# A change to a kernel

A Trainium2 kernel in raw Bass. Each change is traced through the code before it is run; then its result is given, and at the end why.

## The inputs

From the reference program:

~~~python
D_MODEL = 1024
BATCH = 1
SEQ = 512
DEPTH = 1
HEAD_DIM = 64
DIFF_WIDTH = D_MODEL // 2
NSA_WIDTH = D_MODEL - DIFF_WIDTH
DIFF_HEADS = DIFF_WIDTH // (2 * HEAD_DIM)
DIFF_V_DIM = 2 * HEAD_DIM
NSA_HEADS = NSA_WIDTH // HEAD_DIM
NSA_KV_HEADS = 2
NSA_GROUP = NSA_HEADS // NSA_KV_HEADS
CMP_BLOCK = 32
CMP_STRIDE = 16
CMP_HIDDEN = 2 * HEAD_DIM
SLC_BLOCK = 64
SLC_TOP = 16
WINDOW = 512
Q_BLOCK = 128
N_GROUPS = 8
EXPERTS_PER_GROUP = 8
N_EXPERTS = N_GROUPS * EXPERTS_PER_GROUP
TOP_K = 2
D_EXPERT = D_MODEL // 2
MOE_BLOCK = 128
NEG = -1e30
FORCE_BONUS = 1e4
EPS = 1e-6
IN_SPLITS = (DIFF_HEADS * 2 * HEAD_DIM, DIFF_HEADS * 2 * HEAD_DIM, DIFF_HEADS * DIFF_V_DIM,
             NSA_HEADS * HEAD_DIM) + (NSA_KV_HEADS * HEAD_DIM,) * 6 + (3 * NSA_HEADS,)
IN_COLS = sum(IN_SPLITS)
kernel_name = 'hymba_diffattn_nsa_hiermoe_block'
_drawn_inputs = setup_inputs
def setup_inputs(seed: int = 0) -> dict:
    key = jax.random.key(seed)
    ks = jax.random.split(key, 32)
    f32 = jnp.float32
    L, D = DEPTH, D_MODEL
    def nrm(k, shape, scale):
        return jax.random.normal(k, shape, f32) * scale
    return {
        'x': nrm(ks[0], (BATCH, SEQ, D), 1.0),
        'c': nrm(ks[1], (BATCH, D), 1.0),
        'w_ada': nrm(ks[2], (L, D, 6 * D), 0.5 * D ** -0.5),
        'b_ada': nrm(ks[3], (L, 6 * D), 0.02),
        'g_pre_mix': 1.0 + nrm(ks[4], (L, D), 0.05),
        'g_post_mix': 1.0 + nrm(ks[5], (L, D), 0.05),
        'g_pre_ffn': 1.0 + nrm(ks[6], (L, D), 0.05),
        'g_post_ffn': 1.0 + nrm(ks[7], (L, D), 0.05),
        'w_in': nrm(ks[8], (L, D, IN_COLS), D ** -0.5),
        'lam_q1': nrm(ks[9], (L, HEAD_DIM), 0.1),
        'lam_k1': nrm(ks[10], (L, HEAD_DIM), 0.1),
        'lam_q2': nrm(ks[11], (L, HEAD_DIM), 0.1),
        'lam_k2': nrm(ks[12], (L, HEAD_DIM), 0.1),
        'g_subln': 1.0 + nrm(ks[13], (L, DIFF_V_DIM), 0.05),
        'cmp_pos_k': nrm(ks[14], (L, CMP_BLOCK, HEAD_DIM), 0.1),
        'cmp_pos_v': nrm(ks[15], (L, CMP_BLOCK, HEAD_DIM), 0.1),
        'cmp_w1_k': nrm(ks[16], (L, CMP_BLOCK * HEAD_DIM, CMP_HIDDEN), (CMP_BLOCK * HEAD_DIM) ** -0.5),
        'cmp_w1_v': nrm(ks[17], (L, CMP_BLOCK * HEAD_DIM, CMP_HIDDEN), (CMP_BLOCK * HEAD_DIM) ** -0.5),
        'cmp_w2_k': nrm(ks[18], (L, CMP_HIDDEN, HEAD_DIM), CMP_HIDDEN ** -0.5),
        'cmp_w2_v': nrm(ks[19], (L, CMP_HIDDEN, HEAD_DIM), CMP_HIDDEN ** -0.5),
        'w_out': nrm(ks[20], (L, D, D), D ** -0.5),
        'w_router_grp': nrm(ks[21], (L, D, N_GROUPS), D ** -0.5),
        'b_router_grp': nrm(ks[22], (L, N_GROUPS), 0.01),
        'w_router_exp': nrm(ks[23], (L, D, N_EXPERTS), D ** -0.5),
        'b_router_exp': nrm(ks[24], (L, N_EXPERTS), 0.01),
        'w_exp_gate': nrm(ks[25], (L, N_EXPERTS, D, D_EXPERT), D ** -0.5),
        'w_exp_up': nrm(ks[26], (L, N_EXPERTS, D, D_EXPERT), D ** -0.5),
        'w_exp_down': nrm(ks[27], (L, N_EXPERTS, D_EXPERT, D), D_EXPERT ** -0.5),
    }
def setup_inputs(seed=0):
    import zlib
    import numpy as np
    out = dict(_drawn_inputs(seed))
    spreads = {}
    factors = {'g_post_ffn': 4.106,
     'lam_q1': 6.487,
     'lam_k1': 4.659,
     'cmp_pos_k': 8.0,
     'b_router_exp': 2.929}
    for name, (base, spread) in spreads.items():
        noise = np.random.default_rng([zlib.crc32(name.encode()), seed]).standard_normal(out[name].shape)
        drawn = base * np.exp(spread * noise) if base else spread * noise
        out[name] = jnp.asarray(drawn.astype(out[name].dtype))
    for name, factor in factors.items():
        out[name] = (out[name] * factor).astype(out[name].dtype)
    return out
~~~

## The kernel

This version passes the check below. Parts that the changes do not touch are left out, as marked.

~~~python
from contextlib import ExitStack
import concourse.bass as bass
from concourse import mybir
F32 = mybir.dt.float32
I32 = mybir.dt.int32
ALU = mybir.AluOpType
ACT = mybir.ActivationFunctionType
AX = mybir.AxisListType.X
P = 128
D = 1024
SEQ = 512
DC = D // P
NT = SEQ // P
HD = 64
NJ = 4
# ... lines 16 to 23 left out
EPS = 1e-6
# ... lines 25 to 27 left out
NE = 64
# ... lines 29 to 46 left out
    for name, uses in STEP_USES:
        if not (last and name in ("DQ", "DK", "ADA0", "ADA1")):
            at[name] = u
            u += uses
    return at, u
USE, USES = first_uses(False)
LAST_USE, LAST_USES = first_uses(True)
PRE_USES = 20
ALL_USES = PRE_USES + (NJ - 1) * USES + LAST_USES
PRE_PROJ = 14
NBANK = 4
# ... lines 58 to 64 stand in the diff
def build(nc, x, c, w_ada, b_ada, g_pre_mix, g_post_mix, g_pre_ffn, g_post_ffn, w_in,
          lam_q1, lam_k1, lam_q2, lam_k2, g_subln, cmp_pos_k, cmp_pos_v, cmp_w1_k, cmp_w1_v,
          cmp_w2_k, cmp_w2_v, w_out, w_router_grp, b_router_grp, w_router_exp, b_router_exp,
          w_exp_gate, w_exp_up, w_exp_down, out):
    with ExitStack() as ctx:
        def sb(name, shape, dt=F32):
            return ctx.enter_context(nc.sbuf_tensor(name, shape, dt))
        def sem(name):
            return ctx.enter_context(nc.semaphore(name))
        exp_w = sb("exp_w", [P, 2, 3 * 4096])
        stream = sb("stream", [P, 2, 4096])
        ov = sb("ov", [P, 8, SEQ])
        mods = sb("mods", [P, NJ, D])
        modsf = mods[:, :, :].rearrange("p a b -> p (a b)")
        xs = sb("xs", [P, NT, D])
# ... lines 80 to 93 left out
        small = sb("small", [P, 512])
        bias_r = sb("bias_r", [P, NR])
        w_r = sb("w_r", [P, DC, NR])
        e1 = exp_w[:, 1, :]
        hT = e1[:, 0:4096].rearrange("p (c t) -> p c t", c=DC)
# ... lines 99 to 110 left out
        bc_rows = e1[:, 0:7 * D].rearrange("p (r n) -> p r n", r=7)
        w_kv = exp_w[:, 0, 4096:4096 + DC * N_KV].rearrange("p (c n) -> p c n", c=DC)
        ada_early = [exp_w[:, 0, 0:4096], stream[:, 0, :], stream[:, 1, :],
                     mods[:, :, :].rearrange("p a b -> p (a b)")]
        kslc = sb("kslc", [P, SEQ])
        kwin = sb("kwin", [P, SEQ])
        w_slot = stream[:, 0, :].rearrange("p (c n) -> p c n", c=DC)
        ada_slot = stream[:, 1, :].rearrange("p (c n) -> p c n", c=DC)
        wo = stream[:, :, :].rearrange("p a (c n) -> p (a c) n", c=4)
        cs = small[:, 0:8]
        craw = small[:, 8:16]
        cexp = small[:, 16:24]
        shc = small[:, 24:32]
        scc = small[:, 32:40]
        gpc = small[:, 40:48]
        bsh = small[:, 48:56]
        bsc = small[:, 56:64]
        ssq = small[:, 64:68]
        rstd = small[:, 68:72]
        slope = small[:, 72:75]
        qsc = small[:, 75:78]
        sl_r = small[:, 78:81]
        qs_r = small[:, 81:84]
        mx = small[:, 84:108].rearrange("p (m t) -> p m t", m=6)
        nmx = small[:, 108:132].rearrange("p (m t) -> p m t", m=6)
        lsum = small[:, 132:156].rearrange("p (m t) -> p m t", m=6)
        rl = small[:, 156:180].rearrange("p (m t) -> p m t", m=6)
        gcur = small[:, 180:204].rearrange("p (h b t) -> p h b t", h=2, b=3)
        cmx = small[:, 204:212]
        cl = small[:, 212:220]
        lam2 = small[:, 220:222]
        lame = small[:, 222:224]
        nlam = small[:, 224:225]
        gsub = small[:, 225:226]
        gsub2 = small[:, 227:228]
        lamd = small[:, 228:229]
        ssq2 = small[:, 232:240]
        rstd2 = small[:, 240:248]
# ... lines 149 to 154 stand in the diff
        key8 = small[:, 368:376]
        addr_f = small[:, 376:384]
        addr_i = sb("addr_i", [P, 8], I32)
        val_i = sb("val_i", [P, 8], I32)
        n_over = sb("n_over", [1, 1], I32)
        over_e = sb("over_e", [1, MAX_EXTRA + 1], I32)
        sidx = sb("sidx", [P, NCOL], I32)
        scol = sb("scol", [P, 2], I32)
        ovf = ov[:, :, :].rearrange("p a b -> p (a b)")
        hbuf = qdn[:, :, :].rearrange("p a b -> p (a b)")[:, 0:1536].rearrange("p (b n) -> p b n", b=2)
        sg = [hbuf[:, b, 0:256] for b in range(2)]
        hid = [hbuf[:, b, 256:512] for b in range(2)]
        hidT = [hbuf[:, b, 512:768] for b in range(2)]
        h2 = [ov[:, :, t * P:(t + 1) * P].rearrange("p c q -> p q c") for t in range(NT)]
# ... lines 169 to 171 left out
        h2T = [e1[:, (8 + b) * D:(9 + b) * D].rearrange("p (c t) -> p c t", c=DC) for b in range(2)]
        xT = [modsf[:, b * 512:(b + 1) * 512] for b in range(2)]
# ... lines 174 to 176 left out
        xg = qdn[:, 3, :]
        tmpx = ada_acc[:, :, :].rearrange("p a b -> p (a b)")
        sqj = qdn[:, 0:2, :]
        fsqj = tmpx
        ytok = [streamf[:, t * 2 * D:(t + 1) * 2 * D] for t in range(NT)]
# ... lines 182 to 205 left out
        ps = ctx.enter_context(nc.psum_tensor("ps", [P, 8, 512], F32))
        SB, TB, OD, ON = 0, 4, 6, 7
        y_d = nc.dram_tensor("y_d", (2 * 2 * SEQ, D // 2), F32, kind="Internal").ap()
        list_d = nc.dram_tensor("list_d", (CAP * NCOL, 1), I32, kind="Internal").ap()
        d_x, d_c, d_small, d_kv, d_w1 = sem("d_x"), sem("d_c"), sem("d_small"), sem("d_kv"), sem("d_w1")
        d_nv = sem("d_nv")
        d_ada0, d_ada3, d_win, d_ada = sem("d_ada0"), sem("d_ada3"), sem("d_win"), sem("d_ada")
        d_cols, d_wo, d_bc = sem("d_cols"), sem("d_wo"), sem("d_bc")
        d_gu = [sem("d_gu0"), sem("d_gu1"), sem("d_gu2")]
        d_wd = [sem("d_wd0"), sem("d_wd1")]
        k_ident, k_zero, k_const, k_router = sem("k_ident"), sem("k_zero"), sem("k_const"), sem("k_router")
        v_step, v_loop, p_step = sem("v_step"), sem("v_loop"), sem("p_step")
        cexp_ready, acc_ready, h_ready = sem("cexp_ready"), sem("acc_ready"), sem("h_ready")
        ssq_ready, ms_ready, rt_ready, rstd_ready, xn_ready = (
            sem("ssq_ready"), sem("ms_ready"), sem("rt_ready"), sem("rstd_ready"), sem("xn_ready"))
        cols_ready, gelu_ready, lam_ready, lame_ready, gexp_ready, loop_vars = (
            sem("cols_ready"), sem("gelu_ready"), sem("lam_ready"), sem("lame_ready"), sem("gexp_ready"),
            sem("loop_vars"))
        bank_full, bank_free = sem("bank_full"), sem("bank_free")
        tbank_full, tbank_free = sem("tbank_full"), sem("tbank_free")
        adacc_ready, neg_ready, exp_done, p_ready, values_done = (
            sem("adacc_ready"), sem("neg_ready"), sem("exp_done"), sem("p_ready"), sem("values_done"))
        cmp_sub, cmp_exp, sq_ready, subrt_ready, od_free, on_free = (
            sem("cmp_sub"), sem("cmp_exp"), sem("sq_ready"), sem("subrt_ready"), sem("od_free"), sem("on_free"))
        mods_ready, mix_full, mixsq, mixms, mixrt, x1_ready = (
            sem("mods_ready"), sem("mix_full"), sem("mixsq"), sem("mixms"), sem("mixrt"), sem("x1_ready"))
        x1sq, x1ms, x1rt, h2_ready, h2T_full, h2T_ready, rout_full, lg_ready = (
            sem("x1sq"), sem("x1ms"), sem("x1rt"), sem("h2_ready"), sem("h2T_full"),
            sem("h2T_ready"), sem("rout_full"), sem("lg_ready"))
        eg_in, eg_out, e2_in, e2_out, m_ready, rank_full = (
            sem("eg_in"), sem("eg_out"), sem("e2_in"), sem("e2_out"), sem("m_ready"), sem("rank_full"))
        lists_empty, lists_zeroed, lists_stored, lists_loaded, addr_ready, idx_ready, over_ready = (
            sem("lists_empty"), sem("lists_zeroed"), sem("lists_stored"), sem("lists_loaded"),
            sem("addr_ready"), sem("idx_ready"), sem("over_ready"))
        sel_ready, v_moe = sem("sel_ready"), sem("v_moe")
        y_out = [sem("y_out0"), sem("y_out1")]
        idx_cp, xg_full, xg_ready, xT_full, xT_ready, gu_done, sg_ready, hid_ready, hT_full, hidT_ready, d_done, y_ready = (
            sem("idx_cp"), sem("xg_full"), sem("xg_ready"), sem("xT_full"), sem("xT_ready"), sem("gu_done"),
            sem("sg_ready"), sem("hid_ready"), sem("hT_full"), sem("hidT_ready"), sem("d_done"), sem("y_ready"))
        scores_seen, copy_seen = sem("scores_seen"), sem("copy_seen")
        y_back = [sem(f"y_back{t}") for t in range(NT)]
        f_scaled = sem("f_scaled")
        y0_ready, f_ready, fsq, fms, frt, o_ready, stored = (
            sem("y0_ready"), sem("f_ready"), sem("fsq"), sem("fms"), sem("frt"), sem("o_ready"), sem("stored"))
        wg_v = w_exp_gate.rearrange("l e (p c) n -> (l e) p (c n)", p=P)
        wu_v = w_exp_up.rearrange("l e (p c) n -> (l e) p (c n)", p=P)
        wd_v = w_exp_down.rearrange("l e (h p j) n -> (l e h) p (j n)", h=2, p=P)
        gu_rooms = [exp_w[:, 0, 0:8192], exp_w[:, 1, 0:8192], streamf]
        gu_w = [a.rearrange("p (g c n) -> p g c n", g=2, c=DC) for a in gu_rooms]
        dn_w = [exp_w[:, b, 8192:12288].rearrange("p (h j n) -> p h j n", h=2, j=2) for b in range(2)]
        w_in_v = w_in[0].rearrange("(p c) n -> p c n", p=P)
        w_ada_v = w_ada[0].rearrange("(p c) n -> p c n", p=P)
        def xn(t):
            return ovf[:, t * D:(t + 1) * D]
        def one(ap):
            return ap.rearrange("a p n -> (a p) n")
        def load_gu(eng, e, room):
            eng.dma_start(gu_rooms[room][:, 0:4096], one(wg_v[bass.ds(e, 1)])).then_inc(d_gu[room], 16)
# ... lines 264 to 285 left out
        def _(sp):
            sp.dma_start(craw, c.rearrange("a (p n) -> (a p) n", p=P)).then_inc(d_c, 16)
            for i, s in enumerate((d_ada0, d_win, d_ada, d_ada3)):
                if i == 1:
                    sp.dma_start(xs[:, :, :], x[0].rearrange("(t p) n -> p t n", p=P)).then_inc(d_x, 16)
                sp.dma_start(ada_early[i].rearrange("p (c n) -> p c n", c=DC),
# ... lines 292 to 299 left out
            def load_ada(h, half, used):
                sp.wait_ge(adacc_ready, used + AHEAD)
                sp.dma_start(ada_slot, w_ada_v[:, :, bass.ds(h * 512 + (2 * D + half * 512), 512)]).then_inc(d_ada, 16)
# ... lines 303 to 306 left out
            with sp.Fori(0, NJ - 2) as j:
# ... lines 308 to 324 left out
            for i, v in enumerate((b_ada[0:1, 2 * D:3 * D], b_ada[0:1, 3 * D:4 * D], b_ada[0:1, 4 * D:5 * D],
                                   b_ada[0:1, 5 * D:6 * D], g_post_mix, g_pre_ffn, g_post_ffn)):
                sp.dma_start(bc_rows[:, i, :], v.to_broadcast([P, D])).then_inc(d_bc, 16)
            sp.wait_ge(mods_ready, 4)
            load_gu(sp, 1, 1)
            sp.wait_ge(mix_full, NT)
            load_gu(sp, 2, 2)
            sp.wait_ge(rout_full, NT)
# ... lines 333 to 348 left out
            with sp.Fori(0, (NE - 6) // 2) as g:
# ... lines 350 to 366 left out
            with sp.Fori(1, MAX_EXTRA) as k:
# ... lines 368 to 371 left out
            for t in range(NT):
                for kk in range(2):
                    r0 = 2 * (kk * SEQ + t * P)
                    sp.dma_start(ytok[t][:, kk * D:(kk + 1) * D],
                                 y_d[r0:r0 + 2 * P, :].rearrange("(p h) n -> p (h n)", h=2)).then_inc(y_back[t], 16)
            for t in range(NT):
                sp.wait_ge(o_ready, t + 1)
                sp.dma_start(out[0, t * P:(t + 1) * P, :], xs[:, t, :]).then_inc(stored, 16)
            sp.wait_ge(stored, 16 * NT)
        @block.gpsimd
        def _(pool):
            steps = [0]
            def step(ins):
                steps[0] += 1
                ins.then_inc(p_step, 1)
                pool.wait_ge(p_step, steps[0])
# ... lines 388 to 395 left out
                            (bias_r[:, NG:NR], b_router_exp.to_broadcast([P, NE]))]
            assert len(small_loads) == N_SMALL
            step(pool.memset(ident[:, :], 0.0))
            pool.affine_select(out=ident[:, :], in_=ident[:, :], compare_op=ALU.not_equal, fill=1.0, base=0,
                               pattern=[[-1, P]], channel_multiplier=1).then_inc(k_ident, 1)
            pool.memset(ones[:, :], 1.0).then_inc(k_ident, 1)
            pool.memset(qdn[:, :, :], 0.0).then_inc(k_zero, 1)
            pool.memset(kcp[:, :], 0.0).then_inc(k_zero, 1)
            pool.memset(vcp[:, :, :], 0.0).then_inc(k_zero, 1)
            pool.memset(ckp[:, :, 2, :], 0.0).then_inc(k_zero, 1)
            for tile_, vals in ((slope, (1.0, 1.0, 2.0 ** -4)), (sl_r, (0.25, 0.5, 0.5)),
# ... lines 407 to 412 stand in the diff
                               pattern=[[-1, SEQ]], channel_multiplier=1).then_inc(k_const, 1)
            step(pool.iota(dist_c[:, :, :], pattern=[[-P, NT], [CMP_STRIDE, NCP]], base=CMP_BLOCK - 1,
                           channel_multiplier=-1, allow_small_or_imprecise_dtypes=True))
            pool.affine_select(out=dist_c[:, :, :], in_=dist_c[:, :, :], compare_op=ALU.is_ge, fill=NEG,
                               base=-(CMP_BLOCK - 1), pattern=[[P, NT], [-CMP_STRIDE, NCP]],
                               channel_multiplier=1).then_inc(k_const, 1)
            for dst, src in small_loads:
                pool.dma_start(dst, src).then_inc(d_small, 16)
            pool.iota(val_i[:, :], pattern=[[SEQ, 2], [P, NT]], base=0, channel_multiplier=1).then_inc(p_step, 1)
            steps[0] += 1
            pool.memset(sidx[0:CAP, :], NO_ROW).then_inc(lists_empty, 1)
# ... lines 424 to 458 left out
            with pool.Fori(1, NE // 2) as g:
                for b in range(2):
                    pool.wait_ge(y_ready, g * 2 + (b + 1))
                    pool.wait_ge(y_out[b], g * 16)
                    scatter_rows(bass.ds(g * 2 + b, 1), b, idx_cp, g * 2 + (b + 1), y_out[b])
            for b in range(2):
                pool.wait_ge(y_out[b], 16 * (NE // 2))
            pool.wait_ge(over_ready, 2)
            n_blocks = pool.value_load(n_over[0:1, 0:1], min_val=0, max_val=MAX_EXTRA)
            with pool.Fori(0, MAX_EXTRA) as k:
                with pool.If(k < n_blocks):
                    pool.wait_ge(y_ready, k + (NE + 1))
# ... lines 471 to 479 stand in the diff
                return pe.matmul(out_, lhsT, rhs, start=start, stop=stop, skip_group_check=True)
            lo, hi = slice(0, HD), slice(HD, P)
            pe.wait_ge(k_ident, 2)
            def ada_columns(i):
                pe.wait_ge(acc_ready, i + 1)
                for c_ in range(DC):
                    ins = mm(ps[i % 2 * HD:(i % 2 + 1) * HD, SB + i // 2, c_:c_ + 1], ada_acc[:, i % 2, c_::DC], ones[:, 0:1])
                ins.then_inc(bank_full, 1)
            ada_columns(0)
            ada_columns(1)
            for c_ in range(DC):
                if c_ >= 2:
                    pe.wait_ge(tbank_free, c_ - 1)
                for t in range(NT):
                    pe.wait_ge(xn_ready, t + 1)
                    ins = pe.transpose(ps[:, TB + c_ % 2, t * P:(t + 1) * P], xn(t)[:, c_::DC], ident[:, :])
# ... lines 496 to 499 left out
            for i, o in enumerate((0, 128, 256, 512)):
                pe.wait_ge(bank_free, i + 1)
                for c_ in range(DC):
                    if i == 0:
                        pe.wait_ge(h_ready, c_ + 1)
                    ins = mm(ps[:, SB + i, :], w_kv[:, c_, o:o + P], hT[:, c_, :], c_ == 0, c_ == DC - 1)
# ... lines 506 to 509 left out
            for t in range(NT):
                pe.wait_ge(bank_free, 4 + t + 1)
                for o, n, at in ((384, 128, 0), (640, 152, 128)):
                    for c_ in range(DC):
                        ins = mm(ps[:, SB + t, at:at + n], hT[:, c_, t * P:(t + 1) * P], w_kv[:, c_, o:o + n],
                                 c_ == 0, c_ == DC - 1)
# ... lines 516 to 524 left out
            def project(name, u):
                if name == "DV":
                    for t in range(NT):
                        for c_ in range(DC):
                            ins = mm(ps[:, SB + u % NBANK, t * P:(t + 1) * P], hT[:, c_, t * P:(t + 1) * P],
                                     w_slot[:, c_, 256:384], c_ == 0, c_ == DC - 1)
                else:
                    o = {"DQ": 0, "DK": 128, "NQ": 384}[name]
                    for c_ in range(DC):
                        ins = mm(ps[:, SB + u % NBANK, :], w_slot[:, c_, o:o + P], hT[:, c_, :], c_ == 0, c_ == DC - 1)
# ... lines 535 to 642 left out
            with pe.Fori(0, NJ - 1) as j:
# ... lines 644 to 649 left out
            def mixer(t, halves=(0, 1)):
                for n in halves:
                    for c_ in range(DC):
                        ins = mm(ps[:, 2 * t + n, :], ov[:, c_, t * P:(t + 1) * P], wo[:, c_, n * 512:(n + 1) * 512],
                                 c_ == 0, c_ == DC - 1)
                if halves[-1] == 1:
                    ins.then_inc(mix_full, 1)
            def turn_h2(t):
                pe.wait_ge(h2_ready, t + 1)
                for c_ in range(DC):
                    ins = pe.transpose(ps[:, 2 * t + c_ // 4, (c_ % 4) * P:(c_ % 4 + 1) * P], h2_chunk(t, c_), ident[:, :])
                ins.then_inc(h2T_full, 1)
            def logits(t):
                pe.wait_ge(h2T_ready, t + 1)
                for c_ in range(DC):
                    ins = mm(ps[:, 2 * t, 0:NR], h2T[t % 2][:, c_, :], w_r[:, c_, :], c_ == 0, c_ == DC - 1)
                ins.then_inc(rout_full, 1)
# ... lines 667 to 682 left out
            def gather(b):
                for t in range(NT):
                    for h, rows in enumerate((lo, hi)):
                        ins = mm(ps[rows, 0, :].rearrange("p (c q) -> p c q", c=4), sel1[b][:, t, :],
                                 ov[:, 4 * h:4 * h + 4, t * P:(t + 1) * P], t == 0, t == NT - 1)
                ins.then_inc(xg_full, 1)
            def turn_rows():
                for i in range(4):
                    ins = pe.transpose(ps[:, 1, i * P:(i + 1) * P], xg[:, i * P:(i + 1) * P], ident[:, :])
                ins.then_inc(xT_full, 1)
            def gate_up(b, room, done):
                for c_ in range(DC):
                    for h, rows in enumerate((lo, hi)):
                        ins = mm(ps[rows, 2 + b, :].rearrange("p (g n) -> p g n", g=2), xT[b][:, c_ % 4 * P + c_ // 4 * CAP:c_ % 4 * P + (c_ // 4 + 1) * CAP],
                                 gu_w[room][:, :, c_, h * 256:(h + 1) * 256], c_ == 0, c_ == DC - 1)
                ins.then_inc(done, 1)
            def turn_hidden(b, done):
                for jj in range(2):
                    ins = pe.transpose(ps[:, 4 + b, jj * P:(jj + 1) * P], hid[b][:, jj::2], ident[:, :])
                ins.then_inc(done, 1)
            def down(b, done):
                for i in range(4):
                    hf, jj = i // 2, i % 2
                    for n, rows in enumerate((lo, hi)):
                        ins = mm(ps[rows, 6 + b, :], hidT[b][:, jj * P + hf * CAP:jj * P + (hf + 1) * CAP],
                                 dn_w[b][:, hf, jj, n * 512:(n + 1) * 512], i == 0, i == 3)
                ins.then_inc(done, 1)
            def expert(e, b, room, gu_use, use, following):
                pe.wait_ge(xT_ready, e + 1)
                pe.wait_ge(d_gu[room], gu_use * 32 + 32)
                gate_up(b, room, gu_done)
                pe.wait_ge(sel_ready, e + 2)
                gather(following)
                pe.wait_ge(hid_ready, e + 1)
                turn_hidden(b, hT_full)
                pe.wait_ge(xg_ready, e + 2)
                turn_rows()
                pe.wait_ge(hidT_ready, e + 1)
                pe.wait_ge(d_wd[b], use * 32 + 32)
                down(b, d_done)
            pe.wait_ge(sel_ready, 1)
            gather(0)
            pe.wait_ge(xg_ready, 1)
            turn_rows()
            for e in range(3):
                expert(e, e % 2, e, 0, e // 2, 1 - e % 2)
            with pe.Fori(0, (NE - 4) // 2) as g:
                for i in range(2):
                    expert(g * 2 + (3 + i), 1 - i, i, g + 1, g + (1 + i), i)
            expert(NE - 1, 1, 0, NE // 2 - 1, NE // 2 - 1, 0)
            pe.wait_ge(over_ready, 2)
            n_blocks = pe.value_load(n_over[0:1, 0:1], min_val=0, max_val=MAX_EXTRA)
            with pe.Fori(0, MAX_EXTRA) as k:
                with pe.If(k < n_blocks):
                    pe.wait_ge(y_ready, k + NE)
                    expert(k + NE, 0, 1, k + (NE // 2 - 1), k + NE // 2, 0)
                    pe.wait_ge(over_ready, 2)
        @block.scalar
        def _(act):
            act.sem_inc(on_free, AHEAD)
            def cols(v):
                return v.rearrange("a (p n) -> (a p) n", p=P)
            for dst, src in ((gpc, g_pre_mix), (bsh, b_ada[0:1, 0:D]), (bsc, b_ada[0:1, D:2 * D])):
                act.dma_start(dst, cols(src)).then_inc(d_cols, 16)
            act.wait_ge(d_c, 16)
            act.activation(cexp, craw, ACT.Exp, scale=-1.0).then_inc(cexp_ready, 1)
            act.wait_ge(d_x, 16)
            for t in range(NT):
                act.activation(xn(t), xs[:, t, :], ACT.Square, accum_out=ssq[:, t:t + 1]).then_inc(ssq_ready, 1)
            act.wait_ge(ms_ready, 1)
            act.activation(rstd, ssq, ACT.Sqrt).then_inc(rt_ready, 1)
            act.wait_ge(rstd_ready, 1)
            for t in range(NT):
                act.wait_ge(ssq_ready, t + 1)
                act.activation(xn(t), xs[:, t, :], ACT.Copy, scale=rstd[:, t:t + 1]).then_inc(xn_ready, 1)
            for c_ in range(DC):
                act.wait_ge(tbank_full, c_ + 1)
                act.activation(hT[:, c_, :], ps[:, TB + c_ % 2, :], ACT.Copy).then_inc(tbank_free, 1)
            act.wait_ge(k_zero, 4)
            for w in range(2):
                act.wait_ge(tbank_full, DC + w + 1)
                act.activation(ckp[:, w, 2, 0:16], ps[:, TB + w, 0:16], ACT.Copy).then_inc(tbank_free, 1)
# ... lines 765 to 767 left out
            act.activation(gates[:, :, :], gates[:, :, :], ACT.Exp, scale=-1.0).then_inc(gexp_ready, 1)
            for w in range(2):
                act.wait_ge(bank_free, 12 + w + 1)
                act.activation(cmp_g[:, w, 0:62], cmp_h[:, w, 0:62], ACT.Gelu_apprx_tanh,
                               bias=cmp_h[:, w, 62:63]).then_inc(gelu_ready, 1)
# ... lines 773 to 776 left out
            def head_step(j, last):
                at = LAST_USE if last else USE
                def exps(m):
                    act.wait_ge(neg_ready, j * 6 + (m + 1))
                    for i in range(NT):
                        p_ = prob[:, MAPS[m][2], QOFF[i]:QOFF[i] + LEN[i]]
                        ins = act.activation(p_, p_, ACT.Exp, bias=nmx[:, m, i:i + 1], accum_out=lsum[:, m, i:i + 1])
                    ins.then_inc(exp_done, 1)
                def take(unit, k_tiles=range(NT)):
                    act.wait_ge(values_done, j * 6 + (PRE_V + unit - 1))
                    for k in k_tiles:
                        act.wait_ge(tbank_full, j * T_USES + (PRE_T + T_FIRST[unit] + k + 1))
                        act.activation(probT[:, unit % 2, TOFF[k]:TOFF[k] + TLEN[k]], ps[:, TB + k % 2, 0:TLEN[k]],
                                       ACT.Copy).then_inc(tbank_free, 1)
# ... lines 791 to 793 left out
                for hd in range(2):
                    p_ = pc[:, hd, :, :]
                    ins = act.activation(p_, p_, ACT.Exp, scale=slope[:, 1 + hd:2 + hd])
# ... lines 797 to 807 left out
                act.activation(sqv, sqv, ACT.Sqrt).then_inc(subrt_ready, 1)
# ... lines 809 to 812 left out
                for hd in range(2):
                    act.wait_ge(tbank_full, j * T_USES + (PRE_T + T_FIRST[T_C] + hd + 1))
                    act.activation(probT[0:NCP, T_C % 2, hd * SEQ:(hd + 1) * SEQ], ps[0:NCP, TB + hd, :],
                                   ACT.Copy).then_inc(tbank_free, 1)
                take(T_W1)
                act.wait_ge(values_done, j * 6 + (PRE_V + T_W1 + 1))
                act.activation(ovf[:, bass.ds(j * SEQ + 4 * SEQ, SEQ)], ps[:, ON, :], ACT.Copy).then_inc(on_free, 1)
            with act.Fori(0, NJ - 1) as j:
                head_step(j, False)
            head_step(NJ - 1, True)
            def take_h2T(t):
                act.wait_ge(h2T_full, t + 1)
                if t >= 2:
# ... lines 826 to 844 stand in the diff
            act.wait_ge(e2_in, 1)
            act.activation(rt[:, 4, :], rt[:, 4, :], ACT.Exp).then_inc(e2_out, 1)
            def expert(e, b, following, buffer_free):
                act.wait_ge(gu_done, e + 1)
                act.activation(sg[b], ps[:, 2 + b, 0:256], ACT.Silu).then_inc(sg_ready, 1)
                act.wait_ge(xg_full, e + 2)
                act.activation(xg, ps[:, 0, :], ACT.Copy).then_inc(xg_ready, 1)
                act.wait_ge(xT_full, e + 2)
                act.activation(xT[following], ps[:, 1, :], ACT.Copy).then_inc(xT_ready, 1)
                act.wait_ge(d_done, e + 1)
                if buffer_free is not None:
                    act.wait_ge(y_out[b], buffer_free)
                act.activation(yb[b], ps[:, 6 + b, :], ACT.Copy).then_inc(y_ready, 1)
            act.wait_ge(xg_full, 1)
            act.activation(xg, ps[:, 0, :], ACT.Copy).then_inc(xg_ready, 1)
            act.wait_ge(xT_full, 1)
            act.activation(xT[0], ps[:, 1, :], ACT.Copy).then_inc(xT_ready, 1)
            for b in range(2):
                expert(b, b, 1 - b, None)
            with act.Fori(1, NE // 2) as g:
                for b in range(2):
                    expert(g * 2 + b, b, 1 - b, g * 16)
            act.wait_ge(over_ready, 2)
            n_blocks = act.value_load(n_over[0:1, 0:1], min_val=0, max_val=MAX_EXTRA)
            with act.Fori(0, MAX_EXTRA) as k:
                with act.If(k < n_blocks):
                    expert(k + NE, 0, 0, k * 16 + 16 * (NE // 2))
# ... lines 872 to 879 stand in the diff
                act.activation(y0, y0, ACT.Copy, scale=wts[:, t, 0:1]).then_inc(y0_ready, 1)
                if t:
                    root(t - 1)
            root(NT - 1)
        @block.vector
        def _(dve):
            dve.sem_inc(adacc_ready, AHEAD)
            dve.sem_inc(od_free, AHEAD)
            steps = [0]
            def step(ins):
                steps[0] += 1
                ins.then_inc(v_step, 1)
                dve.wait_ge(v_step, steps[0])
            def mean_square(ap, n):
                return dve.tensor_scalar(ap, ap, 1.0 / n, EPS, ALU.mult, ALU.add)
# ... lines 895 to 898 left out
            def weigh(buf, w, advance, last):
                advance(dve.tensor_scalar(ada_acc[:, buf, :], w[:, 0, :], cs[:, 0:1], None, ALU.mult))
                for c_ in range(1, DC):
                    ins = dve.scalar_tensor_tensor(ada_acc[:, buf, :], w[:, c_, :], cs[:, c_:c_ + 1],
                                                   ada_acc[:, buf, :], ALU.mult, ALU.add)
                    if c_ < DC - 1:
                        advance(ins)
                ins.then_inc(last, 1)
            for i, s in enumerate((d_ada0, d_win, d_ada, d_ada3)):
# ... lines 908 to 910 left out
                weigh(i % 2, ada_early[i].rearrange("p (c n) -> p c n", c=DC), step, acc_ready)
                if i == 0:
                    dve.wait_ge(ssq_ready, NT)
                    mean_square(ssq, D).then_inc(ms_ready, 1)
# ... lines 915 to 918 left out
            step(dve.tensor_tensor(bsc, bsc, ps[:, SB + 1, 0:DC], ALU.add))
            dve.scalar_tensor_tensor(scc, bsc, 1.0, gpc, ALU.add, ALU.mult).then_inc(cols_ready, 1)
            dve.tensor_tensor(shc, ps[:, SB, 0:DC], bsh, ALU.add).then_inc(cols_ready, 1)
            dve.wait_ge(cols_ready, 2)
            for c_ in range(DC):
# ... lines 924 to 972 left out
            dve.wait_ge(k_const, N_CONST)
# ... lines 974 to 984 left out
            def head_step(j, last):
# ... lines 986 to 1063 left out
                dve.tensor_scalar(sqv, ps[:, bank(at["SUB"]), :], 1.0 / P, EPS, ALU.mult, ALU.add).then_inc(bank_free, 1)
# ... lines 1065 to 1074 left out
                def ada_row(half):
                    full(at["ADA0"] + half)
                    dve.tensor_copy(modsf[:, bass.ds(j * D + (D + half * 512), 512)],
# ... lines 1078 to 1088 left out
                    ada_row(1)
                assert last or n[0] == V_LOOP, n[0]
            with dve.Fori(0, NJ - 1) as j:
                head_step(j, False)
            head_step(NJ - 1, True)
            dve.wait_ge(d_bc, 16 * 7)
            dve.wait_ge(bank_free, ALL_USES)
            step(dve.tensor_tensor(modsf, modsf, e1[:, 0:4 * D], ALU.add))
            dve.tensor_tensor(mods[:, 0, :], mods[:, 0, :], bc_rows[:, 4, :], ALU.mult).then_inc(mods_ready, 1)
            dve.scalar_tensor_tensor(mods[:, 2, :], mods[:, 2, :], 1.0, bc_rows[:, 5, :], ALU.add, ALU.mult).then_inc(mods_ready, 1)
            dve.tensor_tensor(mods[:, 3, :], mods[:, 3, :], bc_rows[:, 6, :], ALU.mult).then_inc(mods_ready, 2)
# ... lines 1100 to 1119 stand in the diff
            dve.wait_ge(lg_ready, NT)
            dve.wait_ge(k_router, 7)
            b8, b64 = [P, NT, NG], [P, NT, NE]
            mg, v1, v2 = rt[:, 0, :], rt[:, 2, :], rt[:, 3, :]
            e2 = rt[:, 4, :]
            def wide(ap, shape):
                return ap.unsqueeze(2).to_broadcast(shape)
            def first_max(onehot, vals, mval, keyrow, shape, kk_):
                step(dve.tensor_tensor(onehot, vals, wide(mval, shape), ALU.is_equal))
                step(dve.tensor_tensor(onehot, onehot, keyrow.unsqueeze(1).to_broadcast(shape), ALU.mult))
                step(dve.tensor_reduce(kk_, onehot, AX, ALU.max))
# ... lines 1131 to 1172 left out
            def of_chosen(out_, table):
                step(dve.tensor_tensor(pick, oh2, table, ALU.mult))
                step(dve.tensor_reduce(out_.rearrange("p (k t) -> p k t", k=2), pick, AX, ALU.add))
# ... lines 1176 to 1202 left out
            next_one_hots(0, 1, sel_ready)
# ... lines 1204 to 1206 left out
            step(dve.tensor_reduce(small[0:1, OVF:OVF + MAX_EXTRA + 1], oe, AX, ALU.add))
            dve.tensor_scalar(over_e[0:1, :], small[0:1, OVF:OVF + MAX_EXTRA + 1], float(NE - 1), None, ALU.min).then_inc(over_ready, 1)
# ... lines 1209 to 1212 left out
            def expert(e, b, following):
                dve.wait_ge(xg_full, e + 1)
                next_one_hots(following, e * 2 + 3, sel_ready)
                dve.wait_ge(sg_ready, e + 1)
                dve.tensor_tensor(hid[b], sg[b], ps[:, 2 + b, 256:512], ALU.mult).then_inc(hid_ready, 1)
                dve.wait_ge(hT_full, e + 1)
                dve.tensor_copy(hidT[b], ps[:, 4 + b, 0:256]).then_inc(hidT_ready, 1)
            with dve.Fori(0, NE // 2) as g:
                for b in range(2):
                    expert(g * 2 + b, b, 1 - b)
            dve.wait_ge(over_ready, 2)
            n_blocks = dve.value_load(n_over[0:1, 0:1], min_val=0, max_val=MAX_EXTRA)
            with dve.Fori(0, MAX_EXTRA) as k:
# ... lines 1226 to 1243 stand in the diff
        'cmp_w2_k', 'cmp_w2_v', 'w_out', 'w_router_grp', 'b_router_grp', 'w_router_exp', 'b_router_exp',
        'w_exp_gate', 'w_exp_up', 'w_exp_down']
def kernel(**inputs):
    import numpy as _np
    import concourse.bacc as _bacc
    from concourse import mybir as _mybir
    from concourse.bass_utils import run_bass_kernel_spmd as _run
    nc = _bacc.Bacc("TRN2", target_bir_lowering=False, num_devices=1)
    arrays, args = {}, []
    for name in _INS:
        a = _np.ascontiguousarray(inputs[name])
        arrays[f"in_{name}_dram"] = a
        args.append(nc.dram_tensor(f"in_{name}_dram", a.shape, _mybir.dt.from_np(a.dtype), kind="ExternalInput").ap())
    args.append(nc.dram_tensor("out_dram", (1, SEQ, D), F32, kind="ExternalOutput").ap())
# ... lines 1258 to 1260 left out
~~~

## The check

Each version is built for the chip and then run in the instruction-level simulator with its race detector on. The run must end, and the outputs must be finite and agree with the reference within bounds. A version can fail by a data race, a semaphore race, a deadlock, NaN or inf, wrong values, a read of memory that it has not written, or a refusal by the build. The simulator fills memory that was never written with NaN and refuses most reads of bytes that still belong to an earlier tile.

## Change 1, to the kernel above

~~~diff
--- before.py
+++ after.py
@@ -58,7 +58,7 @@
 PRE_T = 10
 T_USES = 22
 N_SMALL = 13
-N_CONST = 14
+N_CONST = 15
 V_LOOP = 40
 AHEAD = 1
 OVF = 400
@@ -149,6 +149,7 @@
         wts = small[:, 248:256].rearrange("p (t k) -> p t k", k=2)
         pgrp = small[:, 256:260]
         rt = small[:, 260:292].rearrange("p (a t) -> p a t", t=NT)
+        epsc = small[:, 292:293]
         extra_row = small[:, 296:360]
         ssq3 = small[:, 360:364]
         rstd3 = small[:, 364:368]
@@ -407,6 +408,7 @@
                                 (qsc, (SCALE, SCALE, SCALE * 16)), (qs_r, (4.0, 2.0, 2.0))):
                 for i, v in enumerate(vals):
                     pool.memset(tile_[:, i:i + 1], v).then_inc(k_const, 1)
+            pool.memset(epsc, EPS).then_inc(k_const, 1)
             step(pool.iota(dist[:, :], pattern=[[1, SEQ]], base=-(SEQ - P), channel_multiplier=-1,
                            allow_small_or_imprecise_dtypes=True))
             pool.affine_select(out=dist[:, :], in_=dist[:, :], compare_op=ALU.is_ge, fill=NEG, base=SEQ - P,
@@ -471,9 +473,9 @@
                     pool.wait_ge(y_out[0], k * 16 + 16 * (NE // 2))
                     scatter_rows(bass.ds(k + NE, 1), 0, idx_cp, k + (NE + 1), y_out[0])
                     pool.wait_ge(over_ready, 2)
-            for t in range(NT):
-                pool.wait_ge(f_scaled, t + 1)
-                pool.tensor_tensor(xs[:, t, :], xs[:, t, :], ytok[t][:, D:2 * D], ALU.add).then_inc(o_ready, 1)
+            for t in range(NT - 1):
+                pool.wait_ge(f_ready, t + 1)
+                pool.tensor_tensor(ytok[t][:, D:2 * D], ytok[t][:, 0:D], mods[:, 3, :], ALU.mult).then_inc(f_scaled, 1)
         @block.tensor
         def _(pe):
             def mm(out_, lhsT, rhs, start=True, stop=True):
@@ -826,19 +828,22 @@
                     act.wait_ge(rout_full, t - 1)
                 act.activation(h2T[t % 2], ps[:, 2 * t:2 * t + 2, :].rearrange("p a (c n) -> p (a c) n", c=4),
                                ACT.Copy).then_inc(h2T_ready, 1)
+            def root_mean(out_, sums):
+                return act.activation(out_, sums, ACT.Sqrt, scale=1.0 / D, bias=epsc)
+            act.wait_ge(k_const, N_CONST)
             act.wait_ge(mods_ready, 4)
             for t in range(NT):
                 act.wait_ge(mix_full, t + 1)
                 act.activation(sqj, ps[:, 2 * t:2 * t + 2, :], ACT.Square, accum_out=ssq2[:, t:t + 1]).then_inc(mixsq, 1)
-                act.wait_ge(mixms, t + 1)
-                act.activation(rstd2[:, t:t + 1], ssq2[:, t:t + 1], ACT.Sqrt).then_inc(mixrt, 1)
+                act.wait_ge(mixsq, t + 1)
+                root_mean(rstd2[:, t:t + 1], ssq2[:, t:t + 1]).then_inc(mixrt, 1)
                 if t:
                     take_h2T(t - 1)
                 act.wait_ge(x1_ready, t + 1)
                 act.activation(sqj, xs[:, t, :].rearrange("p (a b) -> p a b", a=2), ACT.Square,
                                accum_out=ssq2[:, 4 + t:5 + t]).then_inc(x1sq, 1)
-                act.wait_ge(x1ms, t + 1)
-                act.activation(rstd2[:, 4 + t:5 + t], ssq2[:, 4 + t:5 + t], ACT.Sqrt).then_inc(x1rt, 1)
+                act.wait_ge(x1sq, t + 1)
+                root_mean(rstd2[:, 4 + t:5 + t], ssq2[:, 4 + t:5 + t]).then_inc(x1rt, 1)
             take_h2T(NT - 1)
             act.wait_ge(eg_in, 1)
             act.activation(eg, eg, ACT.Exp).then_inc(eg_out, 1)
@@ -872,8 +877,8 @@
             def root(t):
                 act.wait_ge(f_ready, t + 1)
                 act.activation(fsqj, ytok[t][:, 0:D], ACT.Square, accum_out=ssq3[:, t:t + 1]).then_inc(fsq, 1)
-                act.wait_ge(fms, t + 1)
-                act.activation(rstd3[:, t:t + 1], ssq3[:, t:t + 1], ACT.Sqrt).then_inc(frt, 1)
+                act.wait_ge(fsq, t + 1)
+                root_mean(rstd3[:, t:t + 1], ssq3[:, t:t + 1]).then_inc(frt, 1)
             for t in range(NT):
                 act.wait_ge(y_back[t], 32)
                 y0 = ytok[t][:, 0:D]
@@ -1100,20 +1105,19 @@
             dve.wait_ge(mods_ready, 4)
             mixv = [ps[:, 2 * t:2 * t + 2, :] for t in range(NT)]
             for t in range(NT):
-                dve.wait_ge(mixsq, t + 1)
-                mean_square(ssq2[:, t:t + 1], D).then_inc(mixms, 1)
+                dve.wait_ge(mix_full, t + 1)
+                step(dve.tensor_tensor(tmpx.rearrange("p (a b) -> p a b", a=2), mixv[t],
+                                       mods[:, 0, :].rearrange("p (a b) -> p a b", a=2), ALU.mult))
                 dve.wait_ge(mixrt, t + 1)
                 step(dve.reciprocal(rstd2[:, t:t + 1], rstd2[:, t:t + 1]))
-                step(dve.scalar_tensor_tensor(tmpx.rearrange("p (a b) -> p a b", a=2), mixv[t], rstd2[:, t:t + 1],
-                                              mods[:, 0, :].rearrange("p (a b) -> p a b", a=2), ALU.mult, ALU.mult))
-                dve.tensor_tensor(xs[:, t, :], xs[:, t, :], tmpx, ALU.add).then_inc(x1_ready, 1)
-                dve.wait_ge(x1sq, t + 1)
-                mean_square(ssq2[:, 4 + t:5 + t], D).then_inc(x1ms, 1)
+                dve.scalar_tensor_tensor(xs[:, t, :], tmpx, rstd2[:, t:t + 1], xs[:, t, :], ALU.mult, ALU.add).then_inc(x1_ready, 1)
+                dve.wait_ge(x1_ready, t + 1)
+                step(dve.tensor_tensor(h2[t], xs[:, t, :].rearrange("p (q c) -> p q c", c=DC),
+                                       mods[:, 2, :].rearrange("p (q c) -> p q c", c=DC), ALU.mult))
                 dve.wait_ge(x1rt, t + 1)
                 step(dve.reciprocal(rstd2[:, 4 + t:5 + t], rstd2[:, 4 + t:5 + t]))
-                step(dve.scalar_tensor_tensor(h2[t], xs[:, t, :].rearrange("p (q c) -> p q c", c=DC), rstd2[:, 4 + t:5 + t],
-                                              mods[:, 2, :].rearrange("p (q c) -> p q c", c=DC), ALU.mult, ALU.mult))
-                dve.tensor_tensor(h2[t], h2[t], mods[:, 1, :].rearrange("p (q c) -> p q c", c=DC), ALU.add).then_inc(h2_ready, 1)
+                dve.scalar_tensor_tensor(h2[t], h2[t], rstd2[:, 4 + t:5 + t],
+                                         mods[:, 1, :].rearrange("p (q c) -> p q c", c=DC), ALU.mult, ALU.add).then_inc(h2_ready, 1)
             for t in range(NT):
                 dve.wait_ge(rout_full, t + 1)
                 dve.tensor_tensor(lg[:, t, :], ps[:, 2 * t, 0:NR], bias_r[:, :], ALU.add).then_inc(lg_ready, 1)
@@ -1226,18 +1230,19 @@
                 with dve.If(k < n_blocks):
                     expert(k + NE, 0, 0)
             def finish(t):
-                y0, y1 = ytok[t][:, 0:D], ytok[t][:, D:2 * D]
-                dve.wait_ge(fsq, t + 1)
-                mean_square(ssq3[:, t:t + 1], D).then_inc(fms, 1)
                 dve.wait_ge(frt, t + 1)
                 step(dve.reciprocal(rstd3[:, t:t + 1], rstd3[:, t:t + 1]))
-                dve.scalar_tensor_tensor(y1, y0, rstd3[:, t:t + 1], mods[:, 3, :], ALU.mult, ALU.mult).then_inc(f_scaled, 1)
+                dve.wait_ge(f_scaled, t + 1)
+                dve.scalar_tensor_tensor(xs[:, t, :], ytok[t][:, D:2 * D], rstd3[:, t:t + 1], xs[:, t, :], ALU.mult,
+                                         ALU.add).then_inc(o_ready, 1)
             for t in range(NT):
                 y0, y1 = ytok[t][:, 0:D], ytok[t][:, D:2 * D]
                 dve.wait_ge(y0_ready, t + 1)
                 dve.scalar_tensor_tensor(y0, y1, wts[:, t, 1:2], y0, ALU.mult, ALU.add).then_inc(f_ready, 1)
                 if t:
                     finish(t - 1)
+            dve.wait_ge(f_ready, NT)
+            dve.tensor_tensor(ytok[NT - 1][:, D:2 * D], ytok[NT - 1][:, 0:D], mods[:, 3, :], ALU.mult).then_inc(f_scaled, 1)
             finish(NT - 1)
 _INS = ['x', 'c', 'w_ada', 'b_ada', 'g_pre_mix', 'g_post_mix', 'g_pre_ffn', 'g_post_ffn', 'w_in',
         'lam_q1', 'lam_k1', 'lam_q2', 'lam_k2', 'g_subln', 'cmp_pos_k', 'cmp_pos_v', 'cmp_w1_k', 'cmp_w1_v',
~~~

### Trace

1. The hunks, in order.
- `N_CONST` goes from 14 to 15; it is the wait value on `k_const`.
- New view `epsc = small[:, 292:293]`.
- GpSimd gains `memset(epsc, EPS)` with one more `k_const` increment.
- GpSimd tail: the add into `xs` is replaced by a product written to `ytok[t][:, D:2 * D]` for t = 0..2; it waits on `f_ready` and increments `f_scaled`.
- ScalarE mixer loop: `root_mean` with `scale` and `bias=epsc`; a new wait on `k_const`; waits move from `mixms`, `x1ms` to `mixsq`, `x1sq`.
- ScalarE `root`: the wait moves from `fms` to `fsq`.
- VectorE mixer loop: the read of `mixv[t]` (PSUM banks 2t, 2t+1) moves to the top under `mix_full`; the wait on `mixsq` is removed; `h2[t]` is written in two steps.
- VectorE `finish`: it waits on `f_scaled`, writes `xs`, increments `o_ready`; VectorE forms the product for t = 3.

2. `k_const` and `epsc`. The printed increments of the passing version are 4 tiles × 3 values = 12, plus the two `affine_select` increments: 14. The new memset makes 15, equal to `N_CONST`. `rt` ends at column 292 and `extra_row` begins at 296, so column 292 overlaps no printed view. ScalarE runs `act.wait_ge(k_const, N_CONST)` before the first `root_mean`, and 15 needs every increment, the memset's included. The bias is an fp32 `[128, 1]` SBUF pointer and the scale an immediate; the Trainium skill, page "ScalarE: Activation LUTs", allows both forms and gives the function as applied to scale·in + bias. That is sqrt(ssq/1024 + EPS), the value `mean_square` followed by Sqrt gave.

3. ScalarE reading its own accumulator. `ssq2[:, t]` is written by Square with `.then_inc(mixsq, 1)`, and `act.wait_ge(mixsq, t + 1)` stands before the Sqrt. Only ScalarE increments `mixsq`, once a trip: 1, 2, 3, 4. The pairs `x1sq` and `fsq` have the same form, with waits at t + 1. `mixms`, `x1ms` and `fms` lose both their increments and their printed waits, so no printed instruction is left waiting on them.

4. PSUM reads in the mixer loop. TensorE writes banks 2t and 2t+1 in `mixer(t)` and increments `mix_full` on the last matmul. Two readers follow:
- ScalarE: `act.wait_ge(mix_full, t + 1)`, then `act.activation(sqj, ps[:, 2 * t:2 * t + 2, :], ACT.Square, ...)`.
- VectorE: `dve.wait_ge(mix_full, t + 1)`, then `tensor_tensor(tmpx..., mixv[t], ...)`.

In the passing version VectorE read `mixv[t]` only after `wait_ge(mixsq, t + 1)` and `wait_ge(mixrt, t + 1)`, so the Square had completed. Does anything still keep the two reads apart?

5. Trip t = 0, banks 0 and 1, all 128 partitions. Before its read VectorE waits on `mods_ready` ≥ 4 and `mix_full` ≥ 1. ScalarE waits on `k_const` ≥ 15, `mods_ready` ≥ 4 and `mix_full` ≥ 1. `mods_ready` comes from VectorE instructions earlier than the read, `mix_full` from TensorE. The `step` on VectorE's read increments `v_step`, and no printed ScalarE line waits on `v_step`. `dve.wait_ge(mixrt, 1)` comes after the read. The same increment therefore releases both engines onto banks 0 and 1, with no edge either way.

6. Later trips. At t = 1 VectorE has passed `x1rt` ≥ 1, and ScalarE's next instruction after that Sqrt is the Square of banks 2 and 3, needing only `mix_full` ≥ 2. VectorE reads banks 2 and 3 after finishing `h2[0]`; ScalarE waits on `h2T_full` only after its Square. At t = 3 the pattern repeats on banks 6 and 7 with `mix_full` ≥ 4. All four trips have the unordered pair.

7. Both accesses are reads, so does it count? The Trainium skill, page "PSUM — Partial Sum Buffer", states that two engines on one bank and quadrant at once raise a collision error, a ScalarE read against a VectorE read included, and that colliding readers mostly get wrong data. It says to guard by bank and quadrant, not by address. The pair of steps 5 and 6 is a PSUM bank conflict, first at t = 0.

8. The other mixer accesses.
- `tmpx`: written under `step`, read by the instruction that increments `x1_ready`; `dve.wait_ge(x1_ready, t + 1)` follows, before the next trip's write.
- `xs[:, t, :]`: written after `mixrt`; both later readers wait on `x1_ready` ≥ t + 1, and these two reads of SBUF, one by ScalarE and one by VectorE, are harmless.
- `h2[t]` lies in `ov[:, :, t * P:(t + 1) * P]`, which `mixer(t)` reads; `mix_full` ≥ t + 1 has been passed before the earlier write.
- TensorE's `turn_h2(t)` overwrites banks 2t, 2t+1 after `h2_ready` ≥ t + 1, which follows VectorE's stepped read and, through `mixrt`, ScalarE's Square.
- Values: mix·mods0·rstd + x and x1·mods2·rstd + mods1 equal the old products up to rounding. The new `tensor_tensor` has one PSUM input, which is legal.
- Deadlock: ScalarE needs `x1_ready` t + 1, which needs `mixrt` t + 1, already issued; no cycle appears in the printed lines. The TensorE call order, lines 667 to 682, is left out.

9. The tail, `ytok`. GpSimd overwrites `y1` of tile t after `f_ready` ≥ t + 1, the completion of the VectorE instruction that read `y1` and wrote `y0`. ScalarE's Square only reads `y0`. All GpSimd operands are in SBUF. `finish(t)` reads the product after `f_scaled` ≥ t + 1 and writes `xs[:, t, :]`; the store waits on `o_ready` ≥ t + 1, now counted 1 to 4 by VectorE alone.

10. `f_scaled` now has two incrementers. Can VectorE's increment meet a wait meant for GpSimd? VectorE's order is: f_ready 1; f_ready 2, `finish(0)` at ≥ 1; f_ready 3, `finish(1)` at ≥ 2; f_ready 4, `finish(2)` at ≥ 3. Its own increment is issued only after the wait for 3 has passed, which took all three GpSimd increments. It is then the fourth, and `finish(3)` waits for 4. The wait for 1 or 2 depends on GpSimd increments arriving in program order; each product needs a later `f_ready` than the one before, and the Trainium skill does not say that completions of consecutive GpSimd instructions can swap. `dve.wait_ge(f_ready, NT)` orders the t = 3 product after its `y0`.

11. Weighing. Constants, accumulator reads, SBUF hazards and the tail each close on a printed wait. One fault remains: ScalarE's Square and VectorE's `tensor_tensor` read the same two PSUM banks, released by the same `mix_full` value, with the `mixsq` wait gone. The missing order holds on every schedule and is first met at t = 0 on banks 0 and 1, well before the tail. A pass would need the detector to let a read against a read in PSUM through. The forecast is a data race in the form of a PSUM bank conflict.

Verdict before the run: it fails with a data race (chance of passing: 14 in 100).

### Result

The version failed with a data race.

~~~text
PsumBankConflict: PSUM bank conflict (core 0): DVE READ(ps) and the earlier Activation READ(ps) both use PSUM bank 0, partitions 0-31, and nothing orders them: the earlier instruction is Activation instruction #236 and engine DVE is only synchronized with Activation instructions through #235.
Prior Instruction I-2386 : ACT Activation wait:S[mix_full]>=1 out=[dt.float32@qdn_set:[[2048, 128], [1, 1024]], dt.float32@small_set+232:[[512, 128], [1, 1]]] in=[dt.float32@ps_set:[[4096, 128], [1, 1024]], 0, 1, 0] func=ActivationFunctionType.Square  update:S[mixsq]++1
Current Instruction I-3375 : DVE TensorTensor wait:S[mix_full]>=1 out=[dt.float32@ada_acc_set:[[1024, 128], [1, 1024]]] in=[dt.float32@ps_set:[[4096, 128], [1, 1024]], dt.float32@mods_set:[[4096, 128], [1, 1024]]] op=AluOpType.mult  update:S[v_step]++1
~~~

## Trying a fix

Steps 5 to 7 found this fault. Instruction I-2386 is ScalarE's Square into `qdn`, and I-3375 is VectorE's `tensor_tensor` into `tmpx`, which lies in `ada_acc`. Both wait for `mix_full` at 1 and read bank 0. The repair needs the dropped `mixsq` wait before VectorE's read.

~~~diff
--- before.py
+++ after.py
@@ -1106,5 +1106,5 @@
             mixv = [ps[:, 2 * t:2 * t + 2, :] for t in range(NT)]
             for t in range(NT):
-                dve.wait_ge(mix_full, t + 1)
+                dve.wait_ge(mixsq, t + 1)
                 step(dve.tensor_tensor(tmpx.rearrange("p (a b) -> p a b", a=2), mixv[t],
                                        mods[:, 0, :].rearrange("p (a b) -> p a b", a=2), ALU.mult))
~~~

`mixsq` at t + 1 means the Square of banks 2t and 2t+1 has completed, so VectorE reads them afterwards, still before `mixrt`. ScalarE issues its next Square only after `x1_ready` t + 1, which follows VectorE's wait, so the shared semaphore brings no race and no cycle. The Square never waits on VectorE's product. What remains is a fault hidden further on, in the two incrementers of `f_scaled` or in a left-out view over column 292; both look sound. Chance of passing: 90 in 100.

The patched version passed the check.

The run confirms that the `mixsq` wait closes the conflict and that the rest of the change passes the check; the patched version was not run on a chip. It cures the fault and gives up only the overlap of Square and product on the same banks, which the bank rule forbids. "The Square never waits on VectorE's product" holds only within one trip: the next trip's Square follows `x1_ready`, which follows this trip's product.

## Why change 1 failed

The deciding rule stands in the message and in the Trainium skill, page "PSUM — Partial Sum Buffer": two engines may not use one bank and quadrant at once, even when both only read. Before the change, the waits on `mixsq` and `mixrt` ahead of the read of `mixv[t]` kept the readers apart. A chip would be harmed whenever the reads overlap: a collision error and mostly wrong data.

The trace in hindsight. Steps 5 and 7 decided it, and both hold. The result settles the doubt of step 11: the detector does report a read against a read in PSUM. The patched version keeps the lines of steps 2, 3, 9 and 10 and passes, so the check found no fault in them. That covers the waits on `f_scaled` in step 10. Step 8 rested partly on the left-out TensorE call order, and the patched run ended without a deadlock.

To carry over. When a change moves a PSUM access or swaps its wait for the producer's semaphore, list every other engine that touches the same bank in the same quadrant, readers included, and check that waits on completion, direct or in a chain, still order each pair. Readers on two engines that wait on the same TensorE increment are not ordered against each other by it.
